# Trunk layer: pooled, attention and convolution branches, gated merge, feed-forward

A Trainium2 kernel in raw Bass, and a series of changes to it. Each change is traced through the code, then its result is given.

One hand-synchronised program runs on five queues: sync issues the loads, tensor multiplies into an eight-bank `ps`, scalar and vector split operands into high and low parts, and GpSimd builds the pooled means. Weight blocks stream through two slots of `w_raw`, `w_hi` and `w_lo`, counted by `w_arrived`, `w_hi_done` and `w_lo_done`. The attention loop takes 16 steps for each of four head pairs, projecting the next pair while it transposes and weighs the current one. A convolution normalisation follows, and then a gate loop of eight trips merges the three branches through `gate`, `sig_done`, `y_done` and `y_used`. Feed-forward groups close the layer, and semaphore counts alone order work between engines.

## The inputs

The reference program's inputs, by name, type and shape:

~~~text
x: float32 [1, 1024, 1024]
c: float32 [1, 1024]
w_ada: float32 [1, 1024, 6144]
b_ada: float32 [1, 6144]
w_in: float32 [1, 1024, 5376]
b_gate: float32 [1, 3072]
w_pool: float32 [1, 4, 64, 64]
pool_scale: float32 [1, 256]
rel_bias: float32 [1, 8, 257]
conv_w: float32 [1, 31, 256]
conv_b: float32 [1, 256]
conv_ln_g: float32 [1, 256]
conv_ln_b: float32 [1, 256]
w_br_pool: float32 [1, 256, 1024]
w_br_attn: float32 [1, 512, 1024]
w_br_conv: float32 [1, 256, 1024]
w_o: float32 [1, 1024, 1024]
ln_mix_g: float32 [1, 1024]
ln_mix_b: float32 [1, 1024]
w_ff1: float32 [1, 1024, 4096]
b_ff1: float32 [1, 4096]
w_ff2: float32 [1, 4096, 1024]
b_ff2: float32 [1, 1024]
ln_ff_g: float32 [1, 1024]
ln_ff_b: float32 [1, 1024]
~~~

## The kernel

This version passes the check below. Parts that the changes do not touch are left out, as marked.

~~~python
import concourse.bass as bass
from concourse import mybir
from contextlib import ExitStack
SEQ = 1024
D = 1024
P = 128
KT = D // P
ST = SEQ // P
HALF = 512
D_POOL, D_ATTN, D_CONV = 256, 512, 256
CHUNK, N_PREV = 64, 8
HEADS, HEAD_DIM = 8, 64
PAIRS = HEADS // 2
TAPS = 31
REL_CLIP = 128
N_REL = 2 * REL_CLIP + 1
D_FF = 4 * D
BAND_BLOCKS = N_PREV * CHUNK // P + 1
BAND = BAND_BLOCKS * P
ALPHA = 2.0 ** 0.25
EPS = 1e-5
MASKED = -1e30
C_POOL, C_Q = 0, D_POOL
C_K, C_V = C_Q + D_ATTN, C_Q + 2 * D_ATTN
C_CONV = C_Q + 3 * D_ATTN
C_GATE = C_CONV + 2 * D_CONV
R_ADA, R_GATE, R_FF1 = 0, 48, 72
R_CONVB, R_CLNG, R_CLNB, R_PSC = 104, 106, 108, 110
ROWS_A, ROWS_C = 112, 2 * TAPS
# ... lines 30 to 32 left out
GROUP = 4
GROUPS = D_FF // (P * GROUP)
STEPS = 2 * ST
PROJ = 3 * 2 * KT * 3
PER_STEP = PROJ // STEPS
def trunk_layer(nc, x, c, w_ada, b_ada, w_in, b_gate, w_pool, pool_scale, rel_bias, conv_w, conv_b,
# ... lines 39 to 41 left out
    ALU, ACT = mybir.AluOpType, mybir.ActivationFunctionType
    KB = 1024
    base = (nc.sbuf_base + 63) // 64 * 64
    top = nc.sbuf_usable_end
    def at(name, shape, dt, offset):
        size = 4
        for n in shape[1:]:
            size *= n
        assert base + offset + size <= top, (name, base + offset + size - top)
        return nc.alloc_sbuf_tensor_at(name, shape, dt, offset=base + offset)
# ... lines 52 to 57 left out
    X = 120 * KB
# ... lines 59 to 76 left out
    PAD = TAPS - 1
# ... lines 78 to 98 left out
    def little(name, shape):
        nonlocal small
        t = at(name, shape, f32, small)
        n = 4
        for m in shape[1:]:
            n *= m
        small += (n + 31) // 32 * 32
        return t
# ... lines 107 to 121 left out
    rel_dram = nc.dram_tensor("rel_scratch", (HEADS, 768), f32, kind="Internal").ap()
# ... lines 123 to 130 left out
    def win_col(n):
        if n < 4:
            return C_CONV + ((n + 1) % 2) * D_CONV + (n // 2) * P
        if n < N_P1:
            return C_POOL + (n - 4) * P
        pair, part = divmod(n - N_P1, 3)
        return (C_Q, C_K, C_V)[part] + pair * P
    with ExitStack() as ctx:
        ps = ctx.enter_context(nc.psum_tensor("ps", [P, 8, HALF], f32))
        def sem(name):
            return ctx.enter_context(nc.semaphore(name))
        def banks(b, n=2):
            return ps[:, b:b + n, :].rearrange("p b n -> p (b n)")
        def f(ap):
            return ap.bitcast(f32)
        c_in, small_in = sem("c_in"), sem("small_in")
        x_in = [sem(f"x_in{i}") for i in range(ST)]
        ada_in = [sem(f"ada_in{i}") for i in range(3)]
        w_arrived = [sem(f"w_arrived{i}") for i in range(2)]
        pool_w_in, rel_in, rel_stored = sem("pool_w_in"), sem("rel_in"), sem("rel_stored")
        bias_in = [sem(f"bias_in{i}") for i in range(2)]
        row_in = [sem(f"row_in{i}") for i in range(2)]
        res_in = [sem(f"res_in{i}") for i in range(ST)]
        ada_bias_in, ln_in, ln2_in, ff2b_in = sem("ada_bias_in"), sem("ln_in"), sem("ln2_in"), sem("ff2b_in")
        stored = [sem(f"stored{i}") for i in range(2)]
        consts_done, bd_zeroed = sem("consts_done"), sem("bd_zeroed")
        pool_step, dve_step = sem("pool_step"), sem("dve_step")
        c_sig_done, c_act_done, cols_t, cols_done, rel_done = (
            sem("c_sig_done"), sem("c_act_done"), sem("cols_t"), sem("cols_done"), sem("rel_done"))
        partial_done, reduced, mod_done, gates_done = (
            sem("partial_done"), sem("reduced"), sem("mod_done"), sem("gates_done"))
        var_done, std_done, norm_ready, normed = sem("var_done"), sem("std_done"), sem("norm_ready"), sem("normed")
        w_hi_done, w_lo_done = sem("w_hi_done"), sem("w_lo_done")
        row_hi_done, row_lo_done, row_scaled = sem("row_hi_done"), sem("row_lo_done"), sem("row_scaled")
        z_done, u_tmp_done, u_lo_done = sem("z_done"), sem("u_tmp_done"), sem("u_lo_done")
        glu_sig_done, glu_done, zp_done, pooled_done = (
            sem("glu_sig_done"), sem("glu_done"), sem("zp_done"), sem("pooled_done"))
        h_done, half_hi, h_free = sem("h_done"), sem("half_hi"), [sem(f"h_free{i}") for i in range(2)]
        scores_done, biased, exp_done, inv_done = sem("scores_done"), sem("biased"), sem("exp_done"), sem("inv_done")
        pt_done, pt_hi_done, pt_lo_done = sem("pt_done"), sem("pt_hi_done"), sem("pt_lo_done")
        pv_done, o_done, ot_done, ot_copied, bias_ready = (
# ... lines 172 to 188 left out
        block = ctx.enter_context(nc.Block())
        def block_used(n):
            if n < N_P1:
                return z_done, 8 + n + 1
            pair, part = divmod(n - N_P1, 3)
            return h_done, 8 * pair + 2 * part + 2
        W0_GATES = 16 * N_GATE0 // 2
        W0_FF = [W0_GATES + 32 * KT, W0_GATES + 64 * KT]
        def blocks_of(t):
            return min(t + 1, BAND_BLOCKS)
        @block.sync
        def _(sp):
            def load_block(n):
                if n >= 2:
                    sp.wait_ge(w_lo_done, n - 1)
                c0 = win_col(n)
                sp.dma_start(w_raw[n % 2][:, :, :], win_view[:, :, c0:c0 + P]).then_inc(w_arrived[n % 2], 16)
            def load_ada(i):
                if i >= 3:
                    sp.wait_ge(partial_done, i - 2)
                sp.dma_start(ada[i % 3][:, :, :], ada_view[:, :, i * HALF:(i + 1) * HALF]).then_inc(ada_in[i % 3], 16)
            sp.dma_start(c_raw[:, :], c[0].rearrange("(p k) -> p k", k=8)).then_inc(c_in, 16)
            for i in range(ST):
                sp.dma_start(mid[:, i, :], x_rows[i]).then_inc(x_in[i], 16)
            for i in range(3):
                load_ada(i)
# ... lines 215 to 221 left out
            sp.dma_start(rel_ext[:, 0:2 * REL_CLIP], rel_bias[0][:, 1:N_REL]).then_inc(rel_in, 16)
            sp.wait_ge(bd_zeroed, 1)
            for g in range(4):
                lo = 64 * (g % 2)
# ... lines 226 to 240 left out
            load_block(5)
            load_ada(11)
            def load_bias(pair):
                if pair >= 2:
                    sp.wait_ge(biased, STEPS * (pair - 1))
                for h in range(2):
                    head = 2 * pair + h
                    src = bass.AP(rel_dram.tensor, head * 768, [[1, P], [1, BAND]])
                    sp.dma_start(bias_rev[pair % 2][:, h, :], src).then_inc(bias_in[pair % 2], 16)
            load_block(6)
            sp.wait_ge(reduced, 12)
            sp.wait_ge(glu_done, 2)
            sp.wait_ge(u_lo_done, KT)
            sp.wait_ge(rel_stored, 16)
            load_bias(0)
            load_bias(1)
            for n in range(7, N_GATE0):
                if n == N_P1 + 10:
                    load_bias(2)
                load_block(n)
            load_bias(3)
            with sp.Fori(1, KT + 1) as j_next:
                j = j_next - 1
                first = [sp.snap(j * P + (C_GATE + b * D)) for b in range(3)]
                cut = [sp.snap(j * 4 + (N_GATE0 + b - 1)) for b in range(4)]
                for b in range(4):
                    sp.wait_ge(w_lo_done, cut[b])
                    slot = (N_GATE0 + b) % 2
                    if b < 3:
                        sp.dma_start(w_raw[slot][:, :, :], win_view[:, :, bass.ds(first[b], P)])\
                            .then_inc(w_arrived[slot], 16)
                    else:
                        for k0, k1, view in ((0, 2, brp_view), (2, 6, bra_view), (6, 8, brc_view)):
                            sp.dma_start(w_raw[slot][:, k0:k1, :], view[:, :, bass.ds(j_next * P - P, P)])\
                                .then_inc(w_arrived[slot], 16)
            def load_row(q, src):
                sp.dma_start(row_raw[q % 2][:, :], src).then_inc(row_in[q % 2], 16)
# ... lines 278 to 280 left out
            for n in range(2):
                sp.wait_ge(w_lo_done, N_FF0 + n - 1)
                sp.dma_start(w_raw[n][:, :, :], wff1_view[:, :, n * P:(n + 1) * P]).then_inc(w_arrived[n], 16)
            sp.wait_ge(y_used, 3 * KT)
            for q in range(2, KT):
                sp.wait_ge(row_lo_done, q - 1)
# ... lines 287 to 291 left out
                if q >= 4:
                    sp.wait_ge(mg_lo_done, q - 3)
                    sp.dma_start(mid[:, q - 4, :], x_rows[q - 4]).then_inc(res_in[q - 4], 16)
            for i in range(4, ST):
                sp.wait_ge(mg_lo_done, i + 1)
                sp.dma_start(mid[:, i, :], x_rows[i]).then_inc(res_in[i], 16)
            def ff_loads(g, last):
                first = [g * (GROUP * P) + t * P for t in range(GROUP + 2)]
# ... lines 300 to 303 left out
                for t in range(GROUP):
                    sp.wait_ge(row_lo_done, rows_cut[t])
                    sp.dma_start(row_raw[t % 2][:, :], w_ff2[0, bass.ds(first[t], P), :]).then_inc(row_in[t % 2], 16)
                    if not (last and t >= 2):
                        sp.wait_ge(w_lo_done, block_cut[t])
                        sp.dma_start(w_raw[t % 2][:, :, :], wff1_view[:, :, bass.ds(first[t + 2], P)])\
                            .then_inc(w_arrived[t % 2], 16)
            with sp.Fori(0, GROUPS - 1) as g:
                ff_loads(g, False)
# ... lines 313 to 321 left out
        def arrived(n):
            if n < N_GATE0:
                return 16 * (n // 2 + 1)
            j, b = divmod(n - N_GATE0, 4)
            return gate_arrived(j, b)
        def gate_arrived(j, b):
            return (j * 32 + (W0_GATES + (16, 16, 32, 64)[b])) if b % 2 == 0 else (j * 64 + (W0_GATES + (16, 16, 32, 64)[b]))
        def ff_arrived(g, t):
            return g * (16 * GROUP // 2) + (W0_FF[t % 2] + 16 * (t // 2 + 1))
        @block.gpsimd
        def _(pool):
            steps = [0]
            def link(ins):
                steps[0] += 1
                ins.then_inc(pool_step, 1)
                pool.wait_ge(pool_step, steps[0])
            link(nc.gpsimd.memset(ident[:, :], 0.0))
            nc.gpsimd.affine_select(out=ident[:, :], in_=ident[:, :], compare_op=ALU.not_equal, fill=1.0, base=0,
                                    pattern=[[-1, P]], channel_multiplier=1).then_inc(consts_done, 1)
            pool.wait_ge(consts_done, 1)
            nc.gpsimd.memset(ones_row[:, :], 1.0).then_inc(consts_done, 1)
            pool.wait_ge(consts_done, 2)
            nc.gpsimd.memset(w_pool_bd[:, :, :], 0.0).then_inc(bd_zeroed, 1)
            pool.wait_ge(bd_zeroed, 1)
            nc.gpsimd.memset(h_pad[:, :, 0:PAD], 0.0).then_inc(consts_done, 1)
            pool.wait_ge(consts_done, 3)
            for g, window in enumerate((2, 4, 8, 16)):
                rows = slice(64 * (g % 2), 64 * (g % 2) + 64)
# ... lines 350 to 352 left out
            def shifted_sum(dst, src, shift, rows=slice(0, P)):
                link(nc.gpsimd.tensor_copy(dst[rows, 0:shift], src[rows, 0:shift]))
                link(nc.gpsimd.tensor_tensor(dst[rows, shift:SEQ], src[rows, shift:SEQ], src[rows, 0:SEQ - shift],
                                             ALU.add))
            def window_mean(c, half, total):
                rows = slice(64 * half, 64 * half + 64)
                first = total[rows, 0:16]
                link(nc.gpsimd.tensor_tensor(first, first, inv_count[rows, c, :], ALU.mult))
                link(nc.gpsimd.tensor_scalar(total[rows, 16:SEQ], total[rows, 16:SEQ], inv_count[rows, c, 15:16], None,
                                             ALU.mult))
                z = z_pool[rows, c, :]
                ins = nc.gpsimd.tensor_tensor(z, total[rows, :], z, ALU.subtract)
                if half == 1:
                    ins.then_inc(pooled_done, 1)
                    pool.wait_ge(pooled_done, c + 1)
                else:
                    link(ins)
            def mask_bias(pair):
                pool.wait_ge(bias_in[pair % 2], 32 * (pair // 2 + 1))
                link(nc.gpsimd.memset(bias_rev[pair % 2][0:64, :, 0:CHUNK], MASKED))
                nc.gpsimd.memset(bias_rev[pair % 2][64:P, :, BAND - CHUNK:BAND], MASKED).then_inc(bias_ready, 1)
                pool.wait_ge(bias_ready, pair + 1)
            pool.wait_ge(z_done, KT)
            a, b = mid[:, 3, :], mid[:, 4, :]
            pool.wait_ge(zp_done, 1)
            z = z_pool[:, 0, :]
            shifted_sum(a, z, 1)
            shifted_sum(b, a, 2, slice(64, P))
            window_mean(0, 0, a)
            window_mean(0, 1, b)
            mask_bias(0)
            pool.wait_ge(zp_done, 2)
            z = z_pool[:, 1, :]
            shifted_sum(a, z, 1)
            shifted_sum(b, a, 2)
            shifted_sum(a, b, 4)
            shifted_sum(b, a, 8, slice(64, P))
            window_mean(1, 0, a)
            window_mean(1, 1, b)
            for pair in range(1, PAIRS):
                mask_bias(pair)
            pool.wait_ge(gates_done, 4)
            pool.wait_ge(ff2b_in, 16)
            nc.gpsimd.tensor_tensor(ff2_bias[:, :], ff2_bias[:, :], gate_ff[:, :], ALU.mult).then_inc(ff2b_scaled, 1)
        half_after = {}
        for r in range(6):
            half_after[-(-24 * (r + 1) // PER_STEP) - 1] = r
        @block.scalar
        def _(act):
            def copy(out, in_, **kw):
                return nc.scalar.activation(out, in_, ACT.Copy, **kw)
            def cut_hi(n):
                act.wait_ge(w_arrived[n % 2], arrived(n))
                if n >= 2:
                    act.wait_ge(*block_used(n - 2))
                copy(w_hi[n % 2][:, :, :], w_raw[n % 2][:, :, :]).then_inc(w_hi_done, 1)
            act.wait_ge(c_in, 16)
            nc.scalar.activation(c_sig[:, :], c_raw[:, :], ACT.Sigmoid).then_inc(c_sig_done, 1)
# ... lines 411 to 427 left out
            for n in range(N_P1):
# ... lines 429 to 436 left out
                if n >= 4:
                    copy(z_pool[:, n - 4, :], src).then_inc(zp_done, 1)
                cut_hi(n + 2)
            def take_half(pair, r):
                hz = 8 * pair + r
                part, half = divmod(r, 2)
                cs = slice(half * HALF, (half + 1) * HALF)
                src = ps[:, r % 2, :]
                act.wait_ge(h_done, hz + 1)
                if part == 0:
                    if pair >= 2:
                        act.wait_ge(scores_done, STEPS * (pair - 1))
                    elif pair == 0:
                        act.wait_ge(partial_done, 12)
                    copy(q_hi[pair % 2][:, cs], src, scale=HEAD_DIM ** -0.5).then_inc(half_hi, 1)
                elif part == 1:
                    copy(k_hi[pair % 2][:, cs], src).then_inc(half_hi, 1)
                elif part == 2:
                    copy(mid[:, 5, cs], src).then_inc(h_free[r % 2], 1)
                else:
                    if pair >= 2:
                        act.wait_ge(pv_done, STEPS * (pair - 1))
                    copy(v_hi[pair % 2][:, 4 * half:4 * half + 4, :], src.rearrange("p (t d) -> p t d", d=P))\
                        .then_inc(half_hi, 1)
                if r in (1, 3, 5) and N_P1 + 3 * pair + part + 2 < N_GATE0:
                    cut_hi(N_P1 + 3 * pair + part + 2)
            for r in range(6):
                take_half(0, r)
            N_STEPS = PAIRS * STEPS
            for a in range(N_STEPS + 3):
# ... lines 467 to 476 left out
                if 1 <= a <= N_STEPS:
# ... lines 478 to 480 left out
                    if b >= 2:
                        act.wait_ge(pv_done, b - 1)
                    copy(pt_hi[b % 2][:, 0:width], banks(6)[:, 0:width]).then_inc(pt_hi_done, 1)
                if 2 <= a <= N_STEPS + 1:
                    b = a - 2
                    tile, h = divmod(b, 2)
                    col = b % (2 * STEPS)
                    act.wait_ge(pv_done, b + 1)
                    act.wait_ge(inv_done, b + 1)
                    if tile >= 2 and h == 0:
                        act.wait_ge(ot_done, tile - 1)
                    copy(o_row[tile % 2][:, h * HEAD_DIM:(h + 1) * HEAD_DIM], ps[:, 2, 0:HEAD_DIM],
                         scale=inv_sum[:, col:col + 1]).then_inc(o_done, 1)
                if a >= 4 and (a - 4) % 2 == 0 and (a - 4) // 2 < N_STEPS // 2:
                    tile = (a - 4) // 2
                    act.wait_ge(ot_done, tile + 1)
                    if tile == ST:
                        act.wait_ge(pooled_done, 2)
                    t = tile % ST
                    copy(mid[:, 2 + tile // ST, t * P:(t + 1) * P], ps[:, 3, 0:P]).then_inc(ot_copied, 1)
                if pair < PAIRS - 1 and i in half_after:
                    take_half(pair + 1, half_after[i])
            for b in range(2):
                act.wait_ge(w_arrived[b], gate_arrived(0, b))
                act.wait_ge(*block_used(N_GATE0 + b - 2))
                copy(w_hi[b][:, :, :], w_raw[b][:, :, :]).then_inc(w_hi_done, 1)
            for t in range(2):
                act.wait_ge(pm_done, t + 1)
                copy(mid[:, t, :], banks(4 + 2 * t), scale=cols[:, R_PSC + t:R_PSC + t + 1]).then_inc(pm_scaled, 1)
            for t in range(2):
                act.wait_ge(centred, t + 1)
                nc.scalar.activation(sq[:, t, :], mid[:, 6 + t, :], ACT.Square).then_inc(squared, 1)
            act.wait_ge(cvar_read, 1)
            nc.scalar.activation(conv_rstd[:, :], conv_rstd[:, :], ACT.Sqrt).then_inc(cstd_done, 1)
            for t in range(2):
                act.wait_ge(cnormed, t + 1)
                if t == 1:
                    act.wait_ge(conv_done, 1)
                nc.scalar.activation(conv_sig[:, :], mid[:, 6 + t, :], ACT.Sigmoid,
                                     bias=cols[:, R_CLNB + t:R_CLNB + t + 1],
                                     scale=cols[:, R_CLNG + t:R_CLNG + t + 1]).then_inc(conv_sig_done, 1)
            act.wait_ge(pm_scaled, 2)
            act.wait_ge(ot_copied, N_STEPS // 2)
            act.wait_ge(pt_lo_done, N_STEPS)
            for k in range(KT):
                if k == 6:
                    act.wait_ge(conv_done, 2)
                copy(br_hi[:, k, :], mid[:, k, :]).then_inc(br_hi_done, 1)
            act.wait_ge(conv_done, 2)
            with act.Fori(0, KT) as j:
                for b in range(4):
                    if b < 3:
                        act.wait_ge(g_done, j * 3 + (b + 1))
                        if b == 0:
                            act.wait_ge(w_lo_done, j * 4 + (N_GATE0 + 2))
                        nc.scalar.activation(gate[b][:, :], banks(2 * (b % 2)), ACT.Sigmoid,
                                             bias=cols[:, bass.ds(j + (R_GATE + 8 * b), 1)]).then_inc(sig_done, 1)
                    else:
                        act.wait_ge(y_done, j * 3 + 3)
                    act.wait_ge(w_arrived[b % 2], gate_arrived(j, b + 2) if b < 2 else gate_arrived(j + 1, b - 2))
                    copy(w_hi[b % 2][:, :, :], w_raw[b % 2][:, :, :]).then_inc(w_hi_done, 1)
            act.wait_ge(g_done, 3 * KT)
            act.wait_ge(y_done, 3 * KT)
            for k in range(KT):
                act.wait_ge(merged_step, 3 * (k + 1))
                copy(act_hi[:, k, :], mid[:, k, :]).then_inc(mg_hi_done, 1)
                act.wait_ge(row_in[k % 2], 16 * (k // 2 + 1))
                copy(br_hi[:, k, :], row_raw[k % 2][:, :]).then_inc(row_hi_done, 1)
            def norm_tile(count, t, tile):
                act.wait_ge(var_done, count + 1)
                nc.scalar.activation(rstd[:, t:t + 1], rstd[:, t:t + 1], ACT.Sqrt).then_inc(std_done, 1)
                act.wait_ge(norm_ready, count + 1)
                nc.scalar.activation(tile[:, :], mid[:, t, :], ACT.Identity, bias=neg_mean[:, t:t + 1],
                                     scale=rstd[:, t:t + 1]).then_inc(normed, 1)
# ... lines 555 to 568 left out
            def mlp_group(g, last):
                for t in range(GROUP):
# ... lines 571 to 577 left out
                    act.wait_ge(sq_done, g * GROUP + (t + 1))
                    copy(h_hi[:, t, :], tmp[t % 2][:, :]).then_inc(h_hi_done, 1)
                    if not (last and t >= 2):
                        act.wait_ge(w_arrived[t % 2], ff_arrived(g, t + 2))
                        copy(w_hi[t % 2][:, :, :], w_raw[t % 2][:, :, :]).then_inc(w_hi_done, 1)
                    act.wait_ge(row_scaled, g * GROUP + (t + 1))
                    copy(w2_hi[:, t, :], row_raw[t % 2][:, :]).then_inc(row_hi_done, 1)
            with act.Fori(0, GROUPS - 1) as g:
                mlp_group(g, False)
# ... lines 587 to 592 left out
        def _(dve):
            steps = [0]
            def link(ins, offset=0):
                steps[0] += 1
                ins.then_inc(dve_step, 1)
                dve.wait_ge(dve_step, offset + steps[0])
            def cut_lo(n):
                dve.wait_ge(w_hi_done, n + 1)
                nc.vector.tensor_tensor(w_lo[n % 2][:, :, :], w_raw[n % 2][:, :, :], f(w_hi[n % 2][:, :, :]),
                                        ALU.subtract).then_inc(w_lo_done, 1)
            def stats(src, t):
                for half in range(2):
                    ins = nc.vector.bn_stats(bn[:, 6 * half:6 * half + 6], src[:, half * HALF:(half + 1) * HALF])
                link(ins)
                link(nc.vector.bn_aggr(mean_var[:, t, :], bn[:, :]))
                nc.vector.tensor_scalar_add(rstd[:, t:t + 1], mean_var[:, t, 1:2], EPS).then_inc(var_done, 1)
            def scale_bias(count, t):
                dve.wait_ge(std_done, count + 1)
                link(nc.vector.reciprocal(rstd[:, t:t + 1], rstd[:, t:t + 1]))
                nc.vector.scalar_tensor_tensor(out=neg_mean[:, t:t + 1], in0=mean_var[:, t, 0:1], scalar=-1.0,
                                               in1=rstd[:, t:t + 1], op0=ALU.mult, op1=ALU.mult)\
                    .then_inc(norm_ready, 1)
# ... lines 615 to 633 left out
            def gate_chunk(i):
                dve.wait_ge(reduced, i + 1)
                dve.wait_ge(ada_bias_in, 32)
                half = slice(i % 2 * HALF, i % 2 * HALF + HALF)
                dst = (gate_mix if i < 6 else gate_ff)[:, half]
                nc.vector.tensor_tensor(dst, ps[:, 4 + i % 2, :], dst, ALU.add).then_inc(gates_done, 1)
            def mod_columns(c0, bank):
                link(nc.vector.tensor_tensor(mod[:, c0:c0 + 16], ps[:, bank, 0:16], cols[:, c0:c0 + 16], ALU.add))
                nc.vector.tensor_scalar_add(mod[:, c0 + 8:c0 + 16], mod[:, c0 + 8:c0 + 16], 1.0).then_inc(mod_done, 1)
            dve.wait_ge(cols_t, 2)
            nc.vector.tensor_copy(cols[:, 0:ROWS_A], ps[:, 4, 0:ROWS_A])
            nc.vector.tensor_copy(cols[:, ROWS_A:ROWS_A + ROWS_C], ps[:, 5, 0:ROWS_C]).then_inc(cols_done, 1)
            for i in range(4):
                ada_chunk(i)
# ... lines 648 to 662 left out
            for n in range(N_P1):
                for i in chunks_at[n]:
                    ada_chunk(i)
                if n in (1, 3):
                    t = n // 2
                    dve.wait_ge(z_done, KT + n + 1)
                    dve.wait_ge(glu_sig_done, t + 1)
                    dve.wait_ge(consts_done, 3)
                    nc.vector.tensor_tensor(h_pad[:, t, PAD:PAD + SEQ], banks(2), glu_gate[:, :], ALU.mult)\
                        .then_inc(glu_done, 1)
# ... lines 673 to 678 left out
            def take_half_lo(pair, r):
                part, half = divmod(r, 2)
                cs = slice(half * HALF, (half + 1) * HALF)
                src, s = ps[:, r % 2, :], pair % 2
                if part != 2:
                    dve.wait_ge(half_hi, 6 * pair + (r if r < 4 else r - 2) + 1)
                if part == 0:
                    nc.vector.scalar_tensor_tensor(out=q_lo[s][:, cs], in0=src, scalar=HEAD_DIM ** -0.5,
                                                   in1=f(q_hi[s][:, cs]), op0=ALU.mult, op1=ALU.subtract)\
                        .then_inc(h_free[r % 2], 1)
                elif part == 1:
                    nc.vector.tensor_tensor(k_lo[s][:, cs], src, f(k_hi[s][:, cs]), ALU.subtract)\
                        .then_inc(h_free[r % 2], 1)
                elif part == 3:
                    ts = slice(4 * half, 4 * half + 4)
                    nc.vector.tensor_tensor(v_lo[s][:, ts, :], src.rearrange("p (t d) -> p t d", d=P),
                                            f(v_hi[s][:, ts, :]), ALU.subtract).then_inc(h_free[r % 2], 1)
                if r in (1, 3, 5) and N_P1 + 3 * pair + part + 2 < N_GATE0:
                    cut_lo(N_P1 + 3 * pair + part + 2)
            def conv_tap(n):
                t, tap = divmod(n, TAPS)
                w = cols[:, ROWS_A + 2 * tap + t:ROWS_A + 2 * tap + t + 1]
                src, acc = h_pad[:, t, tap:tap + SEQ], mid[:, 6 + t, :]
                if tap == 0:
                    nc.vector.tensor_scalar(acc, src, w, cols[:, R_CONVB + t:R_CONVB + t + 1], ALU.mult, ALU.add)\
                        .then_inc(tap_done, 1)
                else:
                    dve.wait_ge(tap_done, n)
                    nc.vector.scalar_tensor_tensor(out=acc, in0=src, scalar=w, in1=acc, op0=ALU.mult, op1=ALU.add)\
                        .then_inc(tap_done, 1)
# ... lines 709 to 711 left out
            N_STEPS = PAIRS * STEPS
# ... lines 713 to 726 left out
                if a < N_STEPS and i == 0:
                    take_half_lo(pair, 6)
                    take_half_lo(pair, 7)
                if a < 2 * TAPS:
                    conv_tap(a)
                if a >= 1:
                    b = a - 1
                    col, width = b % (2 * STEPS), P * blocks_of(b % STEPS // 2)
                    dve.wait_ge(exp_done, b + 1)
                    nc.vector.reciprocal(inv_sum[:, col:col + 1], row_sum[:, col:col + 1]).then_inc(inv_done, 1)
                    dve.wait_ge(pt_hi_done, b + 1)
                    nc.vector.tensor_tensor(pt_lo[b % 2][:, 0:width], banks(6)[:, 0:width],
                                            f(pt_hi[b % 2][:, 0:width]), ALU.subtract).then_inc(pt_lo_done, 1)
                if pair < PAIRS - 1 and i in half_after:
                    take_half_lo(pair + 1, half_after[i])
            for b in range(2):
                cut_lo(N_GATE0 + b)
            dve.wait_ge(cmean_done, 1)
            for t in range(2):
                acc = mid[:, 6 + t, :]
                nc.vector.scalar_tensor_tensor(out=acc, in0=banks(0), scalar=-1.0 / D_CONV, in1=acc,
                                               op0=ALU.mult, op1=ALU.add).then_inc(centred, 1)
            dve.wait_ge(cvar_done, 1)
            nc.vector.tensor_scalar(conv_rstd[:, :], banks(2), 1.0 / D_CONV, EPS, ALU.mult, ALU.add)\
                .then_inc(cvar_read, 1)
            dve.wait_ge(cstd_done, 1)
            link(nc.vector.reciprocal(conv_rstd[:, :], conv_rstd[:, :]))
            dve.wait_ge(centred, 2)
            dve.wait_ge(squared, 2)
            for t in range(2):
                acc = mid[:, 6 + t, :]
                nc.vector.tensor_tensor(acc, acc, conv_rstd[:, :], ALU.mult).then_inc(cnormed, 1)
            for t in range(2):
                acc = mid[:, 6 + t, :]
                dve.wait_ge(conv_sig_done, t + 1)
                link(nc.vector.tensor_scalar(acc, acc, cols[:, R_CLNG + t:R_CLNG + t + 1],
                                             cols[:, R_CLNB + t:R_CLNB + t + 1], ALU.mult, ALU.add))
                nc.vector.tensor_tensor(acc, acc, conv_sig[:, :], ALU.mult).then_inc(conv_done, 1)
# ... lines 765 to 769 left out
            with dve.Fori(0, KT) as j:
                out_tile = mid[:, bass.ds(j, 1), :].rearrange("p o s -> p (o s)")
                for b in range(4):
                    if b == 3:
                        for y in range(3):
                            dve.wait_ge(y_done, j * 3 + (y + 1))
                            dve.wait_ge(sig_done, j * 3 + (y + 1))
                            dst = out_tile if y == 0 else tmp[y - 1][:, :]
                            nc.vector.tensor_tensor(dst, banks((4, 6, 2)[y]), gate[y][:, :], ALU.mult)\
                                .then_inc(y_used, 1)
                            dve.wait_ge(y_used, j * 3 + (y + 1))
                            if y > 0:
                                if y == 2:
                                    dve.wait_ge(merged_step, j * 3 + 1)
                                nc.vector.tensor_tensor(out_tile, out_tile, tmp[y - 1][:, :], ALU.add)\
                                    .then_inc(merged_step, y)
                    dve.wait_ge(w_hi_done, j * 4 + (N_GATE0 + b + 3))
                    nc.vector.tensor_tensor(w_lo[b % 2][:, :, :], w_raw[b % 2][:, :, :], f(w_hi[b % 2][:, :, :]),
                                            ALU.subtract).then_inc(w_lo_done, 1)
            for k in range(KT):
                dve.wait_ge(mg_hi_done, k + 1)
# ... lines 791 to 797 left out
            for t in range(ST):
                tile, row = tmp[t % 2][:, :], mid[:, t, :]
                dve.wait_ge(mix_done, t + 1)
                if t >= 2:
                    dve.wait_ge(x2_lo_done, t - 1)
                nc.vector.tensor_tensor(tile, banks(2 * (t % 2)), gate_mix[:, :], ALU.mult).then_inc(mix_free, 1)
                dve.wait_ge(mix_free, t + 1)
                dve.wait_ge(res_in[t], 16)
# ... lines 806 to 810 left out
                link(nc.vector.tensor_tensor(tile, tile, ln_g[:, :], ALU.mult))
                nc.vector.tensor_tensor(row, tile, ln_b[:, :], ALU.add).then_inc(x1_done, 1)
                dve.wait_ge(x1_done, t + 1)
                stats(row, t)
# ... lines 815 to 822 left out
            def mlp_group(g, last):
                for t in range(GROUP):
# ... lines 825 to 831 left out
                    if not (last and t >= 2):
                        dve.wait_ge(w_hi_done, g * GROUP + (N_FF0 + t + 3))
                        nc.vector.tensor_tensor(w_lo[t % 2][:, :, :], w_raw[t % 2][:, :, :],
                                                f(w_hi[t % 2][:, :, :]), ALU.subtract).then_inc(w_lo_done, 1)
                    dve.wait_ge(row_hi_done, g * GROUP + (KT + t + 1))
                    nc.vector.tensor_tensor(w2_lo[:, t, :], row[:, :], f(w2_hi[:, t, :]), ALU.subtract)\
# ... lines 838 to 856 left out
        def _(pe):
            def product(out, parts, first, last):
                (sh, sl), (mh, ml) = parts
                nc.tensor.matmul(out, sh, mh, start=first, stop=False)
                nc.tensor.matmul(out, sh, ml, start=False, stop=False)
                return nc.tensor.matmul(out, sl, mh, start=False, stop=last)
            def act_part(k, cs):
                return act_hi[:, k, cs], act_lo[:, k, cs]
            def w_part(n, k):
                return w_hi[n % 2][:, k, :], w_lo[n % 2][:, k, :]
            def half_cols(h):
                return slice(h * HALF, (h + 1) * HALF)
# ... lines 869 to 916 left out
            def project(pair, m):
# ... lines 918 to 921 left out
                if r == 0:
                    pe.wait_ge(w_lo_done, n + 1)
                if kk == 0:
                    wait_bank(pair, hz)
# ... lines 926 to 930 left out
            def wait_bank(pair, r):
                if pair == 0 and r < 2:
                    pe.wait_ge(zp_done, 1)
                else:
                    pe.wait_ge(h_free[r % 2], 4 * pair + r // 2)
            def transpose_v(pair, half):
                if half == 0:
                    for b in range(2):
                        pe.wait_ge(h_free[b], 4 * pair + 3)
                wait_bank(pair, 6 + half)
                for t in range(4 * half, 4 * half + 4):
                    ins = nc.tensor.transpose(ps[:, half, (t % 4) * P:(t % 4 + 1) * P], mid[:, 5, t * P:(t + 1) * P],
                                              ident[:, :])
                ins.then_inc(h_done, 1)
# ... lines 945 to 965 left out
            def transpose_probs(a):
                pe.wait_ge(exp_done, a + 1)
                if a >= 1:
                    pe.wait_ge(pt_lo_done, a)
                for b in range(blocks_of(a % STEPS // 2)):
                    ins = nc.tensor.transpose(banks(6)[:, b * P:(b + 1) * P], probs[a % 2][:, b * P:(b + 1) * P],
                                              ident[:, :])
                ins.then_inc(pt_done, 1)
            def weigh(a):
                pair, i = divmod(a, STEPS)
                t, h = divmod(i, 2)
                nb = blocks_of(t)
                s, ds_ = pair % 2, slice(h * HEAD_DIM, (h + 1) * HEAD_DIM)
                pe.wait_ge(pt_lo_done, a + 1)
                if i == 0:
                    for b in range(2):
                        pe.wait_ge(h_free[b], 4 * pair + 4)
                if a >= 1:
                    pe.wait_ge(o_done, a)
                else:
                    pe.wait_ge(zp_done, 2)
                for b in range(nb):
                    kt = t + 1 - nb + b
                    ins = product(ps[:, 2, 0:HEAD_DIM],
                                  ((pt_hi[a % 2][:, b * P:(b + 1) * P], pt_lo[a % 2][:, b * P:(b + 1) * P]),
                                   (v_hi[s][:, kt, ds_], v_lo[s][:, kt, ds_])), b == 0, b == nb - 1)
                ins.then_inc(pv_done, 1)
            def transpose_o(tile):
                pe.wait_ge(o_done, 2 * tile + 2)
                if tile >= 1:
                    pe.wait_ge(ot_copied, tile)
                nc.tensor.transpose(ps[:, 3, 0:P], o_row[tile % 2][:, :], ident[:, :]).then_inc(ot_done, 1)
            for m in range(PROJ):
                project(0, m)
            N_STEPS = PAIRS * STEPS
# ... lines 1001 to 1004 left out
                    if i == 0:
                        transpose_v(pair, 0)
                        transpose_v(pair, 1)
                if pair < PAIRS - 1:
                    for m in range(PER_STEP * i, PER_STEP * i + PER_STEP // 2):
                        project(pair + 1, m)
                if 1 <= a <= N_STEPS:
                    transpose_probs(a - 1)
                if pair < PAIRS - 1:
                    for m in range(PER_STEP * i + PER_STEP // 2, PER_STEP * (i + 1)):
                        project(pair + 1, m)
                if 2 <= a <= N_STEPS + 1:
                    weigh(a - 2)
                if a >= 4 and a % 2 == 0:
                    transpose_o((a - 4) // 2)
            pe.wait_ge(pooled_done, 2)
            pe.wait_ge(pool_w_in, 64)
            pe.wait_ge(biased, N_STEPS)
            pe.wait_ge(pt_lo_done, N_STEPS)
            for t in range(2):
                for h in range(2):
                    ins = nc.tensor.matmul(ps[:, 4 + 2 * t + h, :], w_pool_bd[:, t, :], z_pool[:, t, half_cols(h)],
                                           start=True, stop=True)
                ins.then_inc(pm_done, 1)
            pe.wait_ge(tap_done, 2 * TAPS)
            for b in range(2):
                pe.wait_ge(h_free[b], 4 * PAIRS)
            for h in range(2):
                for t in range(2):
                    ins = nc.tensor.matmul(ps[:, h, :], ones_row[:, :], mid[:, 6 + t, half_cols(h)],
                                           start=t == 0, stop=t == 1)
            ins.then_inc(cmean_done, 1)
            pe.wait_ge(squared, 2)
            pe.wait_ge(ot_copied, N_STEPS // 2)
            for h in range(2):
                for t in range(2):
                    ins = nc.tensor.matmul(ps[:, 2 + h, :], ones_row[:, :], sq[:, t, half_cols(h)],
                                           start=t == 0, stop=t == 1)
            ins.then_inc(cvar_done, 1)
            pe.wait_ge(centred, 2)
            pe.wait_ge(pm_scaled, 2)
            pe.wait_ge(cvar_read, 1)
            with pe.Fori(0, KT) as j:
                for b in range(3):
                    pe.wait_ge(w_lo_done, j * 4 + (N_GATE0 + b + 1))
                    if b == 2:
                        pe.wait_ge(sig_done, j * 3 + 1)
                    for h in range(2):
                        for k in range(KT):
                            ins = product(ps[:, 2 * (b % 2) + h, :], (w_part(b, k), act_part(k, half_cols(h))),
                                          k == 0, k == KT - 1)
                    ins.then_inc(g_done, 1)
                pe.wait_ge(w_lo_done, j * 4 + (N_GATE0 + 4))
                pe.wait_ge(br_lo_done, KT)
                for y, (k0, k1, bank) in enumerate(((0, 2, 4), (2, 6, 6), (6, 8, 2))):
                    if y == 2:
                        pe.wait_ge(sig_done, j * 3 + 2)
                    for h in range(2):
                        cs = half_cols(h)
                        for k in range(k0, k1):
                            ins = product(ps[:, bank + h, :], (w_part(3, k), (br_hi[:, k, cs], br_lo[:, k, cs])),
                                          k == k0, k == k1 - 1)
                    ins.then_inc(y_done, 1)
            def transpose_x2(t):
                pe.wait_ge(normed, ST + 2 * t + 2)
                if t >= 2:
                    pe.wait_ge(x2_tmp_done, t - 1)
                for k in range(KT):
                    ins = nc.tensor.transpose(banks(4 + 2 * (t % 2))[:, k * P:(k + 1) * P],
                                              tmp[t % 2][:, k * P:(k + 1) * P], ident[:, :])
                ins.then_inc(x2t_done, 1)
            pe.wait_ge(sig_done, 3 * KT)
            pe.wait_ge(y_used, 3 * KT)
            for t in range(ST):
                if t >= 2:
# ... lines 1080 to 1095 left out
            def mlp_group(g, first):
                for t in range(GROUP):
                    pe.wait_ge(w_lo_done, g * GROUP + (N_FF0 + t + 1))
                    if not (first and t < 2):
                        pe.wait_ge(relu_done, g * GROUP + (t - 1))
# ... lines 1101 to 1126 left out
_INS = ['x', 'c', 'w_ada', 'b_ada', 'w_in', 'b_gate', 'w_pool', 'pool_scale', 'rel_bias', 'conv_w', 'conv_b',
        'conv_ln_g', 'conv_ln_b', 'w_br_pool', 'w_br_attn', 'w_br_conv', 'w_o', 'ln_mix_g', 'ln_mix_b',
        'w_ff1', 'b_ff1', 'w_ff2', 'b_ff2', 'ln_ff_g', 'ln_ff_b']
_OUTS = [((1, SEQ, D), 'float32')]
def kernel(**inputs):
# ... lines 1132 to 1137 left out
    for name in _INS:
        a = _np.ascontiguousarray(inputs[name])
        arrays[f"in_{name}_dram"] = a
        args.append(nc.dram_tensor(f"in_{name}_dram", a.shape, _mybir.dt.from_np(a.dtype), kind="ExternalInput").ap())
    for i, (shape, dtype) in enumerate(_OUTS):
        dt = _mybir.dt.from_np(_np.dtype(dtype))
        args.append(nc.dram_tensor(f"out_{i}_dram", shape, dt, kind="ExternalOutput").ap())
# ... lines 1145 to 1149 left out
~~~

## The check

Each version is built for the chip and then run in the instruction-level simulator with its race detector on. The run must end, and the outputs must be finite and agree with the reference within bounds. A version can fail by a data race (a PSUM bank conflict among them), a semaphore race, a deadlock, NaN or inf, wrong values, a read of memory that it has not written, or a refusal by the build. The simulator fills memory that was never written with NaN and refuses most reads of bytes that still belong to an earlier tile.

## Change 1, to the kernel above

~~~diff
--- before.py
+++ after.py
@@ -253,12 +253,10 @@
             sp.wait_ge(u_lo_done, KT)
             sp.wait_ge(rel_stored, 16)
             load_bias(0)
-            load_bias(1)
             for n in range(7, N_GATE0):
-                if n == N_P1 + 10:
-                    load_bias(2)
+                if (n - N_P1) % 3 == 0:
+                    load_bias((n - N_P1) // 3)
                 load_block(n)
-            load_bias(3)
             with sp.Fori(1, KT + 1) as j_next:
                 j = j_next - 1
                 first = [sp.snap(j * P + (C_GATE + b * D)) for b in range(3)]
@@ -500,10 +498,9 @@
                     copy(mid[:, 2 + tile // ST, t * P:(t + 1) * P], ps[:, 3, 0:P]).then_inc(ot_copied, 1)
                 if pair < PAIRS - 1 and i in half_after:
                     take_half(pair + 1, half_after[i])
-            for b in range(2):
-                act.wait_ge(w_arrived[b], gate_arrived(0, b))
-                act.wait_ge(*block_used(N_GATE0 + b - 2))
-                copy(w_hi[b][:, :, :], w_raw[b][:, :, :]).then_inc(w_hi_done, 1)
+            tile = N_STEPS // 2 - 1
+            act.wait_ge(ot_done, tile + 1)
+            copy(mid[:, 2 + tile // ST, (ST - 1) * P:SEQ], ps[:, 3, 0:P]).then_inc(ot_copied, 1)
             for t in range(2):
                 act.wait_ge(pm_done, t + 1)
                 copy(mid[:, t, :], banks(4 + 2 * t), scale=cols[:, R_PSC + t:R_PSC + t + 1]).then_inc(pm_scaled, 1)
@@ -519,6 +516,12 @@
                 nc.scalar.activation(conv_sig[:, :], mid[:, 6 + t, :], ACT.Sigmoid,
                                      bias=cols[:, R_CLNB + t:R_CLNB + t + 1],
                                      scale=cols[:, R_CLNG + t:R_CLNG + t + 1]).then_inc(conv_sig_done, 1)
+            def cut_next_gate_hi(value_arrived, slot):
+                act.wait_ge(w_arrived[slot], value_arrived)
+                copy(w_hi[slot][:, :, :], w_raw[slot][:, :, :]).then_inc(w_hi_done, 1)
+            for b in range(2):
+                act.wait_ge(*block_used(N_GATE0 + b - 2))
+                cut_next_gate_hi(gate_arrived(0, b), b)
             act.wait_ge(pm_scaled, 2)
             act.wait_ge(ot_copied, N_STEPS // 2)
             act.wait_ge(pt_lo_done, N_STEPS)
@@ -531,8 +534,7 @@
                 for b in range(4):
                     if b < 3:
                         act.wait_ge(g_done, j * 3 + (b + 1))
-                        if b == 0:
-                            act.wait_ge(w_lo_done, j * 4 + (N_GATE0 + 2))
+                        act.wait_ge(y_used, j * 3)
                         nc.scalar.activation(gate[b][:, :], banks(2 * (b % 2)), ACT.Sigmoid,
                                              bias=cols[:, bass.ds(j + (R_GATE + 8 * b), 1)]).then_inc(sig_done, 1)
                     else:
@@ -739,13 +741,13 @@
                                             f(pt_hi[b % 2][:, 0:width]), ALU.subtract).then_inc(pt_lo_done, 1)
                 if pair < PAIRS - 1 and i in half_after:
                     take_half_lo(pair + 1, half_after[i])
-            for b in range(2):
-                cut_lo(N_GATE0 + b)
             dve.wait_ge(cmean_done, 1)
             for t in range(2):
                 acc = mid[:, 6 + t, :]
                 nc.vector.scalar_tensor_tensor(out=acc, in0=banks(0), scalar=-1.0 / D_CONV, in1=acc,
                                                op0=ALU.mult, op1=ALU.add).then_inc(centred, 1)
+            for b in range(2):
+                cut_lo(N_GATE0 + b)
             dve.wait_ge(cvar_done, 1)
             nc.vector.tensor_scalar(conv_rstd[:, :], banks(2), 1.0 / D_CONV, EPS, ALU.mult, ALU.add)\
                 .then_inc(cvar_read, 1)
@@ -1017,6 +1019,7 @@
                     weigh(a - 2)
                 if a >= 4 and a % 2 == 0:
                     transpose_o((a - 4) // 2)
+            transpose_o(N_STEPS // 2 - 1)
             pe.wait_ge(pooled_done, 2)
             pe.wait_ge(pool_w_in, 64)
             pe.wait_ge(biased, N_STEPS)
@@ -1047,8 +1050,10 @@
             with pe.Fori(0, KT) as j:
                 for b in range(3):
                     pe.wait_ge(w_lo_done, j * 4 + (N_GATE0 + b + 1))
-                    if b == 2:
-                        pe.wait_ge(sig_done, j * 3 + 1)
+                    if b == 1:
+                        pe.wait_ge(y_used, j * 3)
+                    else:
+                        pe.wait_ge(sig_done, j * 3 + (b // 2))
                     for h in range(2):
                         for k in range(KT):
                             ins = product(ps[:, 2 * (b % 2) + h, :], (w_part(b, k), act_part(k, half_cols(h))),
~~~

It reorders the `load_bias` calls among the block loads, adds a final `transpose_o` and `ot_copied` copy, moves the gate-block cuts later, and changes gate-loop waits. Two things are to be checked: whether each `load_bias` wait on `biased` can be met without the block queued behind it, and whether the `w_hi_done` that `cut_lo` awaits can arrive before `cnormed`.

On the sync queue `load_bias(2)` now stands just ahead of `load_block(n)` for `n` = `N_P1 + 6`, and waits for `biased` at `STEPS * (pair - 1)` = 16, all of pair 0. `half_after` places `r` = 3 at step 10. There `take_half(1, 3)` calls `cut_hi(N_P1 + 3 * pair + part + 2)` with part 1, which is block `N_P1 + 6`.

The scalar engine therefore waits at step 10 on `w_arrived` for the block behind `load_bias(2)`. The vector engine's `take_half_lo(1, 3)` reaches `cut_lo` of that block and waits on the missing `w_hi_done`. Its `pt_lo_done` stands at 10, so the tensor engine cannot get past `transpose_probs(11)`, which needs 11. Pair 0's last steps never run, `biased` stays below 16, and the circle closes.

After the loop, `cut_lo(N_GATE0)` precedes the `cvar_read` increment, while the scalar cut follows `cnormed`, which needs `cvar_read`: a second circle. `transpose_o(N_STEPS // 2 - 1)` also runs twice. Both lie past the attention loop, so the first circle stops everything earlier.

Verdict: it deadlocks.

Result: the version deadlocked.

~~~text
DeadlockException: Deadlock detected!
simulate(): machine quiescent with 28 timeline(s) still parked — deadlock:
  core 0 I-212: parked on SemWait { wait: SyncWait { sync_type: semaphore, id: 170, ant_name: Some("biased"), wait_mode: sem_ge_imm, wait_value: Some(16), wait_reg: None }, receive_overhead_ns: 0 }
  core 0 I-2343: parked on SemWait { wait: SyncWait { sync_type: semaphore, id: 153, ant_name: Some("w_hi_done"), wait_mode: sem_ge_imm, wait_value: Some(13), wait_reg: None }, receive_overhead_ns: 7 }
  core 0 I-2345: parked on DeviceAcquire { device: Engine { engine: DVE, component: WAIT_STAGE }, role: OTHER, parts: DeviceParts { mask: 65535, mode: 0 } }
  core 0 I-4516: parked on DeviceAcquire { device: Engine { engine: PE, component: WAIT_STAGE }, role: OTHER, parts: DeviceParts { mask: 65535, mode: 0 } }
[cut]
~~~

## Change 2, to the kernel above

~~~diff
--- before.py
+++ after.py
@@ -500,10 +500,6 @@
                     copy(mid[:, 2 + tile // ST, t * P:(t + 1) * P], ps[:, 3, 0:P]).then_inc(ot_copied, 1)
                 if pair < PAIRS - 1 and i in half_after:
                     take_half(pair + 1, half_after[i])
-            for b in range(2):
-                act.wait_ge(w_arrived[b], gate_arrived(0, b))
-                act.wait_ge(*block_used(N_GATE0 + b - 2))
-                copy(w_hi[b][:, :, :], w_raw[b][:, :, :]).then_inc(w_hi_done, 1)
             for t in range(2):
                 act.wait_ge(pm_done, t + 1)
                 copy(mid[:, t, :], banks(4 + 2 * t), scale=cols[:, R_PSC + t:R_PSC + t + 1]).then_inc(pm_scaled, 1)
@@ -519,6 +515,12 @@
                 nc.scalar.activation(conv_sig[:, :], mid[:, 6 + t, :], ACT.Sigmoid,
                                      bias=cols[:, R_CLNB + t:R_CLNB + t + 1],
                                      scale=cols[:, R_CLNG + t:R_CLNG + t + 1]).then_inc(conv_sig_done, 1)
+            def cut_next_gate_hi(value_arrived, slot):
+                act.wait_ge(w_arrived[slot], value_arrived)
+                copy(w_hi[slot][:, :, :], w_raw[slot][:, :, :]).then_inc(w_hi_done, 1)
+            for b in range(2):
+                act.wait_ge(*block_used(N_GATE0 + b - 2))
+                cut_next_gate_hi(gate_arrived(0, b), b)
             act.wait_ge(pm_scaled, 2)
             act.wait_ge(ot_copied, N_STEPS // 2)
             act.wait_ge(pt_lo_done, N_STEPS)
@@ -531,8 +533,7 @@
                 for b in range(4):
                     if b < 3:
                         act.wait_ge(g_done, j * 3 + (b + 1))
-                        if b == 0:
-                            act.wait_ge(w_lo_done, j * 4 + (N_GATE0 + 2))
+                        act.wait_ge(y_used, j * 3)
                         nc.scalar.activation(gate[b][:, :], banks(2 * (b % 2)), ACT.Sigmoid,
                                              bias=cols[:, bass.ds(j + (R_GATE + 8 * b), 1)]).then_inc(sig_done, 1)
                     else:
@@ -739,13 +740,13 @@
                                             f(pt_hi[b % 2][:, 0:width]), ALU.subtract).then_inc(pt_lo_done, 1)
                 if pair < PAIRS - 1 and i in half_after:
                     take_half_lo(pair + 1, half_after[i])
-            for b in range(2):
-                cut_lo(N_GATE0 + b)
             dve.wait_ge(cmean_done, 1)
             for t in range(2):
                 acc = mid[:, 6 + t, :]
                 nc.vector.scalar_tensor_tensor(out=acc, in0=banks(0), scalar=-1.0 / D_CONV, in1=acc,
                                                op0=ALU.mult, op1=ALU.add).then_inc(centred, 1)
+            for b in range(2):
+                cut_lo(N_GATE0 + b)
             dve.wait_ge(cvar_done, 1)
             nc.vector.tensor_scalar(conv_rstd[:, :], banks(2), 1.0 / D_CONV, EPS, ALU.mult, ALU.add)\
                 .then_inc(cvar_read, 1)
@@ -1047,8 +1048,10 @@
             with pe.Fori(0, KT) as j:
                 for b in range(3):
                     pe.wait_ge(w_lo_done, j * 4 + (N_GATE0 + b + 1))
-                    if b == 2:
-                        pe.wait_ge(sig_done, j * 3 + 1)
+                    if b == 1:
+                        pe.wait_ge(y_used, j * 3)
+                    else:
+                        pe.wait_ge(sig_done, j * 3 + (b // 2))
                     for h in range(2):
                         for k in range(KT):
                             ins = product(ps[:, 2 * (b % 2) + h, :], (w_part(b, k), act_part(k, half_cols(h))),
~~~

It moves the first two gate-block cuts past the `conv_sig` activations on the scalar engine and past `centred` on the vector engine, and changes gate-loop waits. Two things are to be checked: whether `y_used` at `j * 3` covers the last reads of `gate` and banks 2 to 7, and whether the `conv_sig` and `cut_lo` waits can all be met in their new order.

Each gate trip posts three `y_used`, one per product that reads `gate[y]` and banks `(4, 6, 2)[y]`. A wait at `j * 3` therefore covers every product of the earlier trips. The tensor engine takes it at `b == 1`, before it rewrites banks 2 and 3 and later banks 4 to 7. The scalar engine takes it before each rewrite of `gate[b]`. That place holds.

After the attention loop `w_hi_done` stands at `N_GATE0`, one for each earlier block. The vector engine subtracts the mean, posts `centred` twice, and then enters `cut_lo(N_GATE0 + b)`, whose first wait asks `w_hi_done` for `N_GATE0 + 1`. The increment of `cvar_read` stands behind that call.

The scalar engine squares, then stands at `act.wait_ge(cvar_read, 1)`. Behind it come the square root, the `cnormed` waits, both `conv_sig` activations, and only then `cut_next_gate_hi`, which would post the next `w_hi_done`. The vector engine waits for that copy, and the scalar engine waits for `cvar_read`, still 0. Neither queue moves.

Verdict: it deadlocks.

Result: the version deadlocked.

~~~text
DeadlockException: Deadlock detected!
simulate(): machine quiescent with 13 timeline(s) still parked — deadlock:
  Core 0: DVE waits for ACT, ACT waits for DVE.
  The program has branches, so an instruction said to be still to come may never run.
  Core 0: DVE is stuck at I-2863 (TensorTensor, kernel.py:602): w_hi_done (Sem153) is 18 and must be >= 19. ACT I-1394 (Activation, kernel.py:403) would add 1, but comes 6 instructions after I-1386, where ACT is stuck; 11 more instructions would add to it.
  Core 0: ACT is stuck at I-1386 (Activation, kernel.py:510): cvar_read (Sem188) is 0 and must be >= 1. DVE I-2867 (TensorScalarPtr, kernel.py:751) would add 1, but comes 2 instructions after I-2863, w
~~~

## Change 3, to the kernel above

~~~diff
--- before.py
+++ after.py
@@ -531,8 +531,7 @@
                 for b in range(4):
                     if b < 3:
                         act.wait_ge(g_done, j * 3 + (b + 1))
-                        if b == 0:
-                            act.wait_ge(w_lo_done, j * 4 + (N_GATE0 + 2))
+                        act.wait_ge(y_used, j * 3)
                         nc.scalar.activation(gate[b][:, :], banks(2 * (b % 2)), ACT.Sigmoid,
                                              bias=cols[:, bass.ds(j + (R_GATE + 8 * b), 1)]).then_inc(sig_done, 1)
                     else:
@@ -1047,8 +1046,10 @@
             with pe.Fori(0, KT) as j:
                 for b in range(3):
                     pe.wait_ge(w_lo_done, j * 4 + (N_GATE0 + b + 1))
-                    if b == 2:
-                        pe.wait_ge(sig_done, j * 3 + 1)
+                    if b == 1:
+                        pe.wait_ge(y_used, j * 3)
+                    else:
+                        pe.wait_ge(sig_done, j * 3 + (b // 2))
                     for h in range(2):
                         for k in range(KT):
                             ins = product(ps[:, 2 * (b % 2) + h, :], (w_part(b, k), act_part(k, half_cols(h))),
~~~

In the gate loop it makes the scalar engine wait on `y_used` instead of `w_lo_done`, and gives the tensor engine waits on `sig_done` and `y_used` before its gate products. Two things are to be checked: whether `y_used` at `j * 3` can always be reached without work queued behind its waiters, and whether every rewrite of `gate[b]` follows the vector engine's last read.

The vector engine posts `y_used` three times per trip, at `b == 3`. Trip `j` asks for `j * 3`: zero in trip 0, otherwise the total of the trips before. Those products wait for `y_done` and `sig_done` up to `j * 3`, both posted in trip `j - 1` by the tensor and scalar engines before either reaches trip `j`. The `w_hi_done` waits ahead of them need copies from `b` = 0 to 2 of trip `j - 1`. The tensor engine's `sig_done` target at `b == 2`, `j * 3 + 1`, is the sigmoid of `b == 0`, whose `g_done` comes earlier in the tensor queue. No count lies behind its own waiter.

`gate[y]` is read by one product per trip, and that product's completion posts `y_used`. The Trainium skill's PSUM page says that engine-attached updates fire on completion. The scalar engine now waits for `j * 3` before each sigmoid, so every read of trip `j - 1` has ended. Bank 2 follows the same count at `b == 1`, and banks 0 and 1 follow `sig_done` at `j * 3`. Each copy into `w_hi` still waits for the last matmul that read the slot, and that matmul followed the slot's `w_lo_done`.

Verdict: it passes the check.

Result: the version passed the check.

## Change 4, to the kernel above

~~~diff
--- before.py
+++ after.py
@@ -531,8 +531,7 @@
                 for b in range(4):
                     if b < 3:
                         act.wait_ge(g_done, j * 3 + (b + 1))
-                        if b == 0:
-                            act.wait_ge(w_lo_done, j * 4 + (N_GATE0 + 2))
+                        act.wait_ge(y_used, j * 3)
                         nc.scalar.activation(gate[b][:, :], banks(2 * (b % 2)), ACT.Sigmoid,
                                              bias=cols[:, bass.ds(j + (R_GATE + 8 * b), 1)]).then_inc(sig_done, 1)
                     else:
~~~

It replaces the scalar engine's gate-loop wait on `w_lo_done`, taken only at `b == 0`, with a wait on `y_used` at `j * 3` before each sigmoid. Two things are to be checked: whether `y_used` at `j * 3` orders each write of `gate[b]` after its previous read, and whether each copy into `w_hi` still follows all reads of that slot without the removed wait.

The vector engine reads `gate[y][:, :]` in one product per `y`, and each product posts `y_used`, so trip `j - 1` brings the count to `j * 3`. Each sigmoid of trip `j` now waits for that number before it writes `gate[b]`, and a trip writes each gate once. The count needs `y_done`, `sig_done` and `w_hi_done` of trip `j - 1`, and the scalar queue has passed its share of those. Every write follows the previous read, and the wait can be met.

In step `b` the copy into `w_hi[b % 2]` replaces gate block `4 * j + b`. That block has two readers: the vector subtraction that posts `w_lo_done`, and the tensor products. For `b < 3` the scalar engine waits for `g_done` at `j * 3 + (b + 1)`, posted by the block's last matmul. The tensor engine started those matmuls only after `w_lo_done` reached `j * 4 + (N_GATE0 + b + 1)`, which is the subtraction's own increment. For `b == 3` the wait is `y_done` at `j * 3 + 3`, and its products waited for `j * 4 + (N_GATE0 + 4)`. Both readers have finished in all four steps.

Verdict: it passes the check.

Result: the version passed the check.

## Change 5, on top of change 3

~~~diff
--- before.py
+++ after.py
@@ -738,13 +738,13 @@
                                             f(pt_hi[b % 2][:, 0:width]), ALU.subtract).then_inc(pt_lo_done, 1)
                 if pair < PAIRS - 1 and i in half_after:
                     take_half_lo(pair + 1, half_after[i])
-            for b in range(2):
-                cut_lo(N_GATE0 + b)
             dve.wait_ge(cmean_done, 1)
             for t in range(2):
                 acc = mid[:, 6 + t, :]
                 nc.vector.scalar_tensor_tensor(out=acc, in0=banks(0), scalar=-1.0 / D_CONV, in1=acc,
                                                op0=ALU.mult, op1=ALU.add).then_inc(centred, 1)
+            for b in range(2):
+                cut_lo(N_GATE0 + b)
             dve.wait_ge(cvar_done, 1)
             nc.vector.tensor_scalar(conv_rstd[:, :], banks(2), 1.0 / D_CONV, EPS, ALU.mult, ALU.add)\
                 .then_inc(cvar_read, 1)
@@ -1016,6 +1016,7 @@
                     weigh(a - 2)
                 if a >= 4 and a % 2 == 0:
                     transpose_o((a - 4) // 2)
+            transpose_o(N_STEPS // 2 - 1)
             pe.wait_ge(pooled_done, 2)
             pe.wait_ge(pool_w_in, 64)
             pe.wait_ge(biased, N_STEPS)
~~~

It moves `cut_lo` for the first two gate blocks after the `centred` subtraction and adds one `transpose_o(N_STEPS // 2 - 1)` after the attention loop. Two things are to be checked: whether the added write to `ps[:, 3, 0:P]` is ordered after every scalar-engine read of that region, and whether `cmean_done` can be reached before `w_lo_done` counts those two blocks.

The scalar loop runs `a` up to `N_STEPS + 2` = 66, so its last copy from `ps[:, 3, 0:P]` has `tile` = 31. It waits for `ot_done` at 32 and posts the 32nd `ot_copied`. In the version it starts from, `transpose_o((a - 4) // 2)` is the only source of `ot_done`, so the loop itself already transposes tile 31.

The added `transpose_o(N_STEPS // 2 - 1)` is the 33rd such transpose into that region. Its waits are `o_done` at 64, already met, and `ot_copied` at `tile` = 31, which the copy of tile 30 satisfies. Nothing makes it wait for the 32nd copy, so the tensor engine may write bank 3 while the scalar engine reads it. The bytes would be equal, but the Trainium skill's PSUM page says a write and a read of one bank and quadrant collide and can return wrong data.

For the second place, `cmean_done` needs `tap_done`, `h_free` and the attention counts, none of which counts those two blocks in `w_lo_done`. The scalar cuts still stand before `pm_done`, so the moved `cut_lo` can be met.

Verdict: it fails with a data race.

Result: the version failed with a data race.

~~~text
PsumBankConflict: PSUM bank conflict (core 0): Activation READ(ps) and the earlier PE WRITE(ps) both use PSUM bank 3, partitions 0-31, and nothing orders them: the earlier instruction is PE instruction #2279 and engine Activation is only synchronized with PE instructions through #2278. Two engines may not access one 2048-byte PSUM bank within the same 32-partition quadrant at the same time, reads included and whether or not their bytes overlap (here partitions 0-127 on PE and 0-127 on Activation): the bank is one single-ported RAM per partition and the hardware does not arbitrate. On trn2 the NEFF runs to completion and NRT reports TRAINIUM_NC_ERROR_TYPE_PSUM_COLLISION (NRT_EXEC_COMPLETED_WITH_ERR, code 1004), a colliding read can return corrupted data and a colliding Activation or DVE write is mostly dropped; measured for every pairing of a PE write, an Activation read or write and a DVE read or write in one block, clean across quadrants and across banks. Order the two with a semaphore wait, or put them on different banks. (neuron-cc's scheduler fences such pairs, in a pass concourse does not run; Tile serializes the accesses to each PSUM bank.)
[cut]
~~~

## Change 6, on top of change 3

~~~diff
--- before.py
+++ after.py
@@ -531,7 +531,8 @@
                 for b in range(4):
                     if b < 3:
                         act.wait_ge(g_done, j * 3 + (b + 1))
-                        act.wait_ge(y_used, j * 3)
+                        if b == 0:
+                            act.wait_ge(w_lo_done, j * 4 + (N_GATE0 + 2))
                         nc.scalar.activation(gate[b][:, :], banks(2 * (b % 2)), ACT.Sigmoid,
                                              bias=cols[:, bass.ds(j + (R_GATE + 8 * b), 1)]).then_inc(sig_done, 1)
                     else:
~~~

It restores the scalar engine's gate-loop wait on `w_lo_done` at `b == 0` in place of `y_used`, leaving the tensor engine's newer waits as they are. Two things are to be checked: whether `w_lo_done` at `j * 4 + (N_GATE0 + 2)` implies that the previous `gate` values were read, and whether that count is reachable given the tensor engine's `y_used` and `sig_done` waits.

The two `cut_lo` calls before the gate loop bring `w_lo_done` to `N_GATE0 + 2`, and each vector trip adds four. The value `j * 4 + (N_GATE0 + 2)` is thus, for `j` above 0, the last cut of trip `j - 1`, at `b == 3`. In that step the three products that read `gate[y]` come first, and `dve.wait_ge(y_used, j * 3 + (y + 1))` holds the queue until each has completed. The count therefore implies that the previous gates were read, and the scalar waits at `b == 0`, before all three sigmoids.

That last cut needs `w_hi_done` at the same number: `N_GATE0 + 2` before the loop plus four scalar copies per trip. The scalar engine makes the fourth copy of trip `j - 1` before it reaches this wait. The copy needs `y_done` at `3 * j`, the end of tensor trip `j - 1`. In that trip the tensor engine asks for `y_used` at `3 * (j - 1)` and `sig_done` at no more than `3 * (j - 1) + 2`. These come from earlier trips or from sigmoids ahead of the copy, so none of them depends on trip `j`.

Verdict: it passes the check.

Result: the version passed the check.
